# A change to a kernel

A Trainium2 kernel in raw Bass. Each change is traced through the code before it is run; then its result is given, and at the end why.

## The inputs

From the reference program:

~~~python
D_MODEL = 1024
BATCH = 1
SEQ = 512
DEPTH = 2
N_GROUPS = 4
GROUP_WIDTH = D_MODEL // N_GROUPS
D_MIX = N_GROUPS * GROUP_WIDTH
CONV_KERNEL = 31
MLA_HEADS = 4
MLA_NOPE = 64
MLA_ROPE = 32
MLA_V = GROUP_WIDTH // MLA_HEADS
MLA_Q_RANK = 192
MLA_KV_RANK = 128
DIFF_HEADS = 4
DIFF_HALF = GROUP_WIDTH // DIFF_HEADS // 2
DIFF_V = 2 * DIFF_HALF
POOL_WINDOWS = (2, 4, 8, 16)
POOL_GROUPS = len(POOL_WINDOWS)
POOL_CH = GROUP_WIDTH // POOL_GROUPS
REL_BUCKETS = 32
REL_MAX_DIST = 128
MEM_LEN = 256
XA_HEADS = 4
XA_HEAD_DIM = D_MODEL // XA_HEADS
D_FF = 2816
FFN_CONV = 3
QBLK = 128
ROPE_BASE = 10000.0
NEG_INF = -1e30
IN_SIZES = (2 * GROUP_WIDTH,
            MLA_Q_RANK, MLA_KV_RANK, MLA_ROPE,
            GROUP_WIDTH, GROUP_WIDTH, GROUP_WIDTH,
            GROUP_WIDTH)
D_IN = sum(IN_SIZES)
IN_SPLITS = tuple(int(s) for s in np.cumsum(IN_SIZES)[:-1])
kernel_name = 'hybrid_parallel_head_group_block'
~~~

The reference program's inputs, by name, type and shape:

~~~text
x: float32 [1, 512, 1024]
mem: float32 [1, 256, 1024]
positions: int32 [512]
rel_bias: float32 [32, 4]
norm_mix: float32 [2, 1024]
w_in: float32 [2, 1024, 1888]
w_out: float32 [2, 1024, 1024]
conv_dw: float32 [2, 31, 256]
conv_dw_b: float32 [2, 256]
conv_ln_g: float32 [2, 256]
conv_ln_b: float32 [2, 256]
conv_pw: float32 [2, 256, 256]
conv_pw_b: float32 [2, 256]
mla_q_norm: float32 [2, 192]
mla_w_uq: float32 [2, 192, 384]
mla_kv_norm: float32 [2, 128]
mla_w_ukv: float32 [2, 128, 512]
diff_lq1: float32 [2, 32]
diff_lk1: float32 [2, 32]
diff_lq2: float32 [2, 32]
diff_lk2: float32 [2, 32]
diff_subln: float32 [2, 64]
pool_w: float32 [2, 4, 64, 64]
pool_scale: float32 [2, 256]
norm_xa: float32 [2, 1024]
mem_norm: float32 [2, 1024]
xa_wq: float32 [2, 1024, 1024]
xa_wk: float32 [2, 1024, 1024]
xa_wv: float32 [2, 1024, 1024]
xa_wo: float32 [2, 1024, 1024]
norm_ffn: float32 [2, 1024]
ffn_up: float32 [2, 1024, 5632]
ffn_dw: float32 [2, 3, 5632]
ffn_dw_b: float32 [2, 5632]
ffn_down: float32 [2, 2816, 1024]
norm_final: float32 [1024]
~~~

## The kernel

This version passes the check below. Parts that the changes do not touch are left out, as marked.

~~~python
from contextlib import ExitStack
import math
import numpy as np
import concourse.bass as bass
from concourse import mybir
F32 = mybir.dt.float32
F32R = mybir.dt.float32r
BF16 = mybir.dt.bfloat16
I32 = mybir.dt.int32
ACT = mybir.ActivationFunctionType
ALU = mybir.AluOpType
AX = mybir.AxisListType
P = 128
D = 1024
S = 512
L = 2
KT = D // P
GW = 256
# ... lines 19 to 21 left out
M = 256
# ... lines 23 to 27 left out
RING = 6
# ... lines 29 to 31 left out
N_IN, N_WK, N_WV, N_OUT, N_WQ, N_WO, N_UP = 0, 15, 23, 31, 39, 47, 55
GROUP = 8
GROUPS = FT // GROUP
REST = FT - GROUPS * GROUP
N_GROUP = 2 * GROUP + KT
N_LAST = N_UP + GROUPS * N_GROUP
N_END = N_LAST + 2 * REST + KT
GROUP_TILES = [GROUP] * GROUPS + [REST]
# ... lines 40 to 49 left out
for _name, _w in (("ident", P), ("ones", P), ("bones", P), ("pair", P), ("invf", 1), ("phase", 1),
# ... lines 51 to 53 left out
    _n += _w
NCC = _n
SW_UQ0, SW_UQ1, SW_K, SW_V, SW_PW, SW_POOL, NSW = 0, 512, 1024, 1280, 1536, 2048, 2304
# ... lines 57 to 68 stand in the diff
for _i in range(2):
    _at = V_FREED["dve"].index(f"diff{_i}")
    V_FREED["dve"][_at:_at + 2] = [f"sub{_i}", f"diff{_i}"]
NORMS = ("stat_mix", "stat_xa", "stat_ffn")
HEAD_ENDS = {1: "mla0", 3: "mla1", 5: "diff0", 7: "diff1", 8: "xo1", 9: "xo3"}
class Steps:
    def __init__(self, eng, sem):
        self.eng, self.sem, self.base, self.n = eng, sem, 0, 0
    def __call__(self, ins):
        self.n += 1
        ins.then_inc(self.sem, 1)
        self.eng.wait_ge(self.sem, self.base + self.n)
    def enter(self, base):
        self.saved, self.base, self.n = self.n, base, 0
    def leave(self, per, times):
        assert self.n == per, (self.n, per)
        self.n, self.base = self.saved + per * times, 0
def block_program(nc, xT, memT, pos, const, vecs, small, w_first, w_main, w_up, w_down, w_last, out):
    with ExitStack() as ctx:
# ... lines 88 to 98 left out
        def sb(name, shape, dt, at=None):
            size = (2 if dt == BF16 else 4) * int(np.prod(shape[1:]))
            if at is None:
                at = top[0]
                top[0] += (size + 31) // 32 * 32
                assert top[0] <= start + arena_bytes, (name, top[0] - start)
            return nc.alloc_sbuf_tensor_at(name, shape, dt, offset=at), at
        x_sb, _ = sb("x_sb", [P, KT, S], F32)
        a_hi, a_at = sb("a_hi", [P, KT, S], F32R)
        a_lo, _ = sb("a_lo", [P, KT, S], F32R)
        b_hi, bh_at = sb("b_hi", [P, KT, S], F32R)
        b_lo, bl_at = sb("b_lo", [P, KT, S], F32R)
        mask, _ = sb("mask", [P, 4, S], BF16)
        raw, _ = sb("raw", [P, 2, KT * P], F32)
        wh, _ = sb("wh", [P, 2, KT, P], F32R)
        wl, _ = sb("wl", [P, 2, KT, P], F32R)
        cst, _ = sb("cst", [P, NCC], F32)
        vec, _ = sb("vec", [P, NV], F32)
        sw, _ = sb("sw", [P, NSW], F32)
# ... lines 118 to 124 stand in the diff
        rec, _ = sb("rec", [P, 64], F32)
        wgt, _ = sb("wgt", [P, 16], F32)
        xneg, _ = sb("xneg", [P, 16], F32)
        lqk, _ = sb("lqk", [P, 2, 32], F32)
        fvec, _ = sb("fvec", [P, 8], F32)
        lam, _ = sb("lam", [P, 8], F32)
        ering, e_at = sb("ering", [P, RING, S], F32)
        conv_in, ci_at = sb("conv_in", [P, 2, CPAD + S], F32)
        acc, _ = sb("acc", [P, 2, S], F32)
# ... lines 134 to 141 stand in the diff
        vm, _ = sb("vm", [P, 4, GW], F32)
        vc, _ = sb("vc", [P, 4, GW], F32)
        memh, _ = sb("memh", [P, KT, M], F32R, a_at)
        meml, _ = sb("meml", [P, KT, M], F32R, a_at + 8192)
        pt0, _ = sb("pt0", [P, 4, S], F32, a_at + 16384)
        pt1, _ = sb("pt1", [P, 4, S], F32, a_at + 24576)
# ... lines 148 to 154 stand in the diff
        qm01, _ = sb("qm01", [P, 2, S], F32, bh_at + 4 * 2048)
        qm23, _ = sb("qm23", [P, 2, S], F32, bl_at + 4 * 2048)
        vct, _ = sb("vct", [P, 2, S], F32, e_at)
        bias, _ = sb("bias", [P, 4, S], F32, ci_at)
        vx, _ = sb("vx", [P, 2, D], F32, cq_at)
        qx, _ = sb("qx", [P, KT, S], F32, qc_at)
        up, up_at = sb("up", [P, 2, 2 + S], F32, kx_at)
        yy, _ = sb("yy", [P, 2, S], F32, up_at + 4128)
        sg, _ = sb("sg", [P, S], F32, up_at + 4128 + 4096)
# ... lines 164 to 169 stand in the diff
        delta, at = sb("delta", [P, 4], F32, at + 2688)
        lf, at = sb("lf", [P, 8 * 132], F32, at + 64)
# ... lines 172 to 177 left out
        psum = ctx.enter_context(nc.psum_tensor("psum", [P, 8, 512], F32))
        G = [psum[:, 0, :], psum[:, 1, :]]
        SC = [psum[:, 2, :], psum[:, 3, :]]
        TR = [psum[:, 4, :], psum[:, 5, :]]
        V = [psum[:, 6, :], psum[:, 7, :]]
# ... lines 183 to 186 left out
        ident, ones = c("ident", 0, P), c("ones", 0, P)
        in_x, in_c, in_p, in_m = sem("in_x"), sem("in_c"), sem("in_p"), sem("in_m")
        w_load = [sem("w_load0"), sem("w_load1")]
        w_hi, w_lo = sem("w_hi"), sem("w_lo")
        g_full, g_dve, g_act = sem("g_full"), sem("g_freed_by_dve"), sem("g_freed_by_act")
        v_full, v_dve, v_act = sem("v_full"), sem("v_freed_by_dve"), sem("v_freed_by_act")
# ... lines 193 to 210 left out
        y_hi, y_lo = sem("y_hi"), sem("y_lo")
# ... lines 212 to 214 left out
        p_ready, t_full, t_free, pv_done = sem("p_ready"), sem("t_full"), sem("t_free"), sem("pv_done")
        bias_in = [sem(f"bias_in{i}") for i in range(4)]
        sub_sq = sem("sub_squared")
        qk_h, qk_l = sem("diff_qk_hi"), sem("diff_qk_lo")
        terms_in = [sem(f"terms_in{i}") for i in range(3)]
# ... lines 220 to 222 left out
        u_in, y0_in, yc_in, sg_in, act_in, act_hi, act_lo = (
            sem("up_in"), sem("tap0_in"), sem("taps_in"), sem("silu_in"), sem("act_in"), sem("act_hi"),
            sem("act_lo"))
# ... lines 226 to 230 left out
        with nc.Block() as block:
# ... lines 232 to 279 left out
            def _(dve):
# ... lines 281 to 328 left out
                for i in range(4):
                    last = dve.tensor_copy(
# ... lines 331 to 359 left out
            def _(pe):
# ... lines 361 to 365 left out
                def tile(s, par):
                    for g in range(8):
                        pe.wait_ge(ind_in, s * 8 + g + 1)
                        pe.matmul(V[par], lh[:, P * g:P * g + P], ind[:, g % 4, :], start=(g == 0), stop=False)
                        last = pe.matmul(V[par], ll[:, P * g:P * g + P], ind[:, g % 4, :], start=False,
# ... lines 371 to 379 left out
        with nc.Fori(0, L) as layer:
            with nc.Block() as block:
# ... lines 382 to 388 left out
                def g_dve_count(n, phase):
                    return n + 1 if phase == "in" else n + 1 - (N_OUT - N_WK)
                @block.sync
                def _(sp):
                    def load(n, b, src, width=KT * P):
                        sp.wait_ge(w_lo, n - 1)
                        sp.dma_start(raw[:, b, 0:width], src).then_inc(w_load[b], 16)
                    def loads_of(base, count, src, width=KT * P, src_base=0):
# ... lines 397 to 409 stand in the diff
                    sp.dma_start(memf[:], mem_norm).then_inc(memf_in, 16)
# ... lines 411 to 431 stand in the diff
                        loads_of(base, 2 * GROUP, w_up, src_base=2 * GROUP * g)
                        loads_of(base + 2 * GROUP, KT, w_down, src_base=KT * g)
                    loads_of(N_LAST, 2 * REST, w_up, src_base=2 * GROUP * GROUPS)
                    loads_of(N_LAST + 2 * REST, KT, w_last, REST * P)
                    for b in (1, 0):
                        sp.wait_ge(w_lo, N_END - b)
                        sp.dma_start(raw[:, b, :], w_first[layer + 1, b]).then_inc(w_load[b], 16)
                    for b in range(2):
                        sp.wait_ge(w_load[b], ((N_END + 1 - b) // 2) * 16)
                @block.gpsimd
                def _(pool):
                    step = Steps(pool, pool_steps)
                    pool.memset(conv_in[:, :, 0:CPAD], 0.0).then_inc(pads, 1)
                    pool.memset(ud[:, :, 0:PPAD], 0.0).then_inc(pads, 1)
# ... lines 446 to 453 stand in the diff
                        u = ud[:, i, :]
                        step(pool.tensor_tensor(psa[:, 0:526], u[:, 1:527], u[:, 0:526], ALU.add))
                        if i == 0:
                            step(pool.tensor_tensor(psb[64:P, 0:524], psa[64:P, 2:526], psa[64:P, 0:524], ALU.add))
                            wins = ((slice(0, 64), psa, 14), (slice(64, P), psb, 12))
                        else:
                            step(pool.tensor_tensor(psb[:, 0:524], psa[:, 2:526], psa[:, 0:524], ALU.add))
                            step(pool.tensor_tensor(psa[:, 0:520], psb[:, 4:524], psb[:, 0:520], ALU.add))
                            step(pool.tensor_tensor(psb[64:P, 0:512], psa[64:P, 8:520], psa[64:P, 0:512], ALU.add))
                            wins = ((slice(0, 64), psa, 8), (slice(64, P), psb, 0))
                        for rows, win, o in wins:
# ... lines 465 to 469 left out
                            pool.tensor_tensor(u[rows, PPAD:PPAD + S], win[rows, o:o + S], u[rows, PPAD:PPAD + S],
                                               ALU.subtract).then_inc(ud_done, 1)
# ... lines 472 to 487 left out
                def _(act):
# ... lines 489 to 495 left out
                    def v_wait(name):
                        act.wait_ge(v_full, V_AT[name] + 1)
                        return V[V_AT[name] % 2]
                    def v_freed(name):
                        act.wait_ge(v_dve, V_FREED["dve"].index(name) + 1)
                    def split_x(i, norm, gain):
                        n = norm * KT + i
                        act.activation(a_hi[:, i, :], x_sb[:, i, :], ACT.Copy, scale=gain).then_inc(x_hi, 1)
# ... lines 504 to 514 left out
                        act.wait_ge(g_dve, 2 * i + 1)
                        act.activation(sqx[:, i, :], sqx[:, i, :], ACT.Sigmoid).then_inc(gate_out, 1)
                    for n in range(3, 15):
# ... lines 518 to 524 stand in the diff
                            act.activation(sqx[:, 0, :], cq[:, 0, :], ACT.Square).then_inc(cq_sq, 1)
                            act.activation(sqx[0:64, 1, :], cq[0:64, 1, :], ACT.Square).then_inc(cq_sq, 1)
                            act.activation(ssum[:], ckv[:], ACT.Square).then_inc(cq_sq, 1)
# ... lines 528 to 533 left out
                    act.wait_ge(g_full, N_WK)
                    for k in range(KT):
                        act.activation(memh[:, k, :], memf[:, k, :], ACT.Copy, scale=v("g_mem", k)).then_inc(m_hi, 1)
                        if k == 1:
                            ps = v_wait("kr")
                            act.activation(km[64:P, :, :], ps[64:P, :].rearrange("p (o s) -> p o s", o=1)
                                           .broadcast_to([64, 4, S]), ACT.Copy).then_inc(v_act, 1)
                    for h in range(4):
                        act.activation(km[0:64, h, :], v_wait(f"kn{h}")[0:64, :], ACT.Copy).then_inc(v_act, 1)
                    for i in range(2):
                        act.activation(vm[:, 2 * i:2 * i + 2, :], v_wait(f"vm{i}").rearrange("p (t f) -> p t f", t=2),
                                       ACT.Copy).then_inc(v_act, 1)
# ... lines 546 to 548 left out
                    for n in range(N_WK, N_WV):
# ... lines 550 to 552 left out
                        if n == N_WK + 3:
                            act.wait_ge(lam_in, 2)
                            act.activation(lam[:, 2:4], lam[:, 0:2], ACT.Exp).then_inc(lam_e, 1)
                    def exp_map(m):
                        act.wait_ge(s_seen, m + 1)
                        e = ering[:, m % RING, :]
                        act.activation(e, e, ACT.Exp, bias=mins[:, m:m + 1], scale=-1.0,
                                       accum_out=sums[:, m:m + 1]).then_inc(e_done, 1)
                    def head_used(head):
                        if head % 2 == 0 and head < 8:
                            act.wait_ge(pv_done, head // 2 + 1)
                        else:
                            act.wait_ge(v_full, V_AT[HEAD_ENDS[head]] + 1)
                    def evict_pt(u):
                        head, qb = u // 4, u % 4
                        act.wait_ge(t_full, u + 1)
                        if head >= 2:
                            head_used(head - 2)
                        act.activation(pt[head % 2][:, :, qb * P:qb * P + P],
                                       TR[u % 2].rearrange("p (k q) -> p k q", k=4), ACT.Copy).then_inc(t_free, 1)
                    for t in range(37):
                        if t < 16:
                            exp_map(t)
# ... lines 576 to 583 stand in the diff
                                act.wait_ge(v_full, V_AT[f"vx{i // 2 - 1}"] + 1)
# ... lines 585 to 596 stand in the diff
                            for i in range(2):
                                if i == 0:
                                    act.wait_ge(cent, 1)
                                else:
                                    v_freed("ln_mean")
                                act.activation(sqx[:, i, :], acc[:, i, :], ACT.Square).then_inc(cent_sq, 1)
                        if t == 14:
                            act.activation(rtmp[:], v_wait("ln_var"), ACT.Sqrt, bias=c("eps5"),
# ... lines 605 to 607 left out
                                act.wait_ge(cn, i + 1)
                                act.activation(sqx[:, i, :], sqx[:, i, :], ACT.Silu, bias=v("ln_b", i),
                                               scale=v("ln_g", i)).then_inc(silu, 1)
# ... lines 611 to 617 stand in the diff
                        if t in (26, 34):
                            i = t // 8 - 3
                            act.activation(sqx[:, 0, :], v_wait(f"diff{i}"), ACT.Square).then_inc(sub_sq, 1)
# ... lines 621 to 624 left out
                        if t in (28, 36):
                            i = t // 8 - 3
                            v_freed(f"diff{i}")
                            act.activation(b_hi[:, 4 + i, :], sqx[:, 1, :], ACT.Copy).then_inc(y_hi, 1)
# ... lines 629 to 677 left out
                    for g in range(GROUPS + 1):
                        tiles, base, f0 = GROUP_TILES[g], N_UP + g * N_GROUP, g * GROUP
# ... lines 680 to 697 left out
                def _(dve):
                    step = Steps(dve, dve_steps)
                    def lo(n, b=None):
                        b = n % 2 if b is None else b
                        dve.wait_ge(w_hi, n + 1)
                        dve.tensor_tensor(wl[:, b].rearrange("p k m -> p (k m)"), raw[:, b, :],
                                          wh[:, b].rearrange("p k m -> p (k m)").bitcast(F32),
                                          ALU.subtract).then_inc(w_lo, 1)
                    def v_wait(name):
                        dve.wait_ge(v_full, V_AT[name] + 1)
                        return V[V_AT[name] % 2]
                    def own_v(name):
                        dve.wait_ge(v_dve, V_FREED["dve"].index(name) + 1)
                    def inverse(name, roots):
                        dve.wait_ge(root, roots)
                        dve.reciprocal(rbc[:] if name in NORMS else rtmp[:], rtmp[:]).then_inc(v_dve, 1)
                        own_v(name)
                    def scaled(n, dst, b=None):
                        b = n % 2 if b is None else b
                        dve.wait_ge(g_full, n + 1)
                        dve.tensor_tensor(dst, G[b], rbc[:], ALU.mult).then_inc(g_dve, 1)
                    dve.wait_ge(vec_in, 16)
# ... lines 720 to 726 stand in the diff
                        for _ in range(min(count, len(taps))):
                            i, j = taps.pop(0)
                            win, w = conv_in[:, i, j:j + S], v("dw", TAPS * i + j)
                            if j == 0:
                                step(dve.tensor_scalar(acc[:, i, :], win, w, v("conv_b", i), ALU.mult, ALU.add))
                            else:
                                ins = dve.scalar_tensor_tensor(acc[:, i, :], win, w, acc[:, i, :], ALU.mult, ALU.add)
                                if j < TAPS - 1:
                                    step(ins)
                                else:
                                    ins.then_inc(acc_done, 1)
                    def latents(part):
                        if part == 0:
                            inverse("stat_q", 2)
                            for i, rows in enumerate((slice(0, P), slice(0, 64))):
                                g = vec[rows, VCOLS["qn"] + i:VCOLS["qn"] + i + 1]
                                dve.scalar_tensor_tensor(cq[rows, i, :], cq[rows, i, :], g, rtmp[rows, :],
                                                         ALU.mult, ALU.mult).then_inc(qkv_n, 1)
# ... lines 745 to 765 left out
                                step(dve.tensor_tensor(lqk[:, i, :], v("lam", 64 * i, 32), v("lam", 64 * i + 32, 32),
                                                       ALU.mult))
# ... lines 768 to 773 left out
                    def q_head(h):
                        dve.tensor_tensor(qm(h), v_wait(f"uq{h}"), rope[:], ALU.mult).then_inc(v_dve, 1)
                    for k in range(KT):
# ... lines 777 to 779 left out
                        dve.scalar_tensor_tensor(meml[:, k, :], memf[:, k, :], v("g_mem", k),
                                                 memh[:, k, :].bitcast(F32), ALU.mult, ALU.subtract).then_inc(m_lo, 1)
                    convolve(10)
                    for n in range(N_WK, N_WV):
                        lo(n + 2)
                        convolve(1)
                    dve.wait_ge(lam_e, 1)
                    step(dve.scalar_tensor_tensor(lam[:, 4:5], lam[:, 3:4], v("li"), lam[:, 2:3],
                                                  ALU.subtract, ALU.subtract))
                    def negatives(m, add, scale):
                        dve.wait_ge(s_full, m + 1)
                        if m >= RING:
                            old = m - RING
# ... lines 793 to 803 stand in the diff
                            negatives(2 * t - 16, bias[:, u % 4, :], C_DIFF)
                            negatives(2 * t - 15, bias[:, u % 4, :], C_DIFF)
                        if 1 <= t < 17:
# ... lines 807 to 826 stand in the diff
                        if t == 11:
                            ps = v_wait("ln_mean")
                            dve.wait_ge(acc_done, 2)
                            for i in range(2):
                                dve.scalar_tensor_tensor(acc[:, i, :], ps, -1.0 / GW, acc[:, i, :],
                                                         ALU.mult, ALU.add).then_inc(cent if i == 0 else v_dve, 1)
                            own_v("ln_mean")
                        if t == 14:
# ... lines 835 to 841 stand in the diff
                                                         b_hi[:, i, :].bitcast(F32), ALU.add, ALU.subtract).then_inc(v_dve, 1)
                        if t in (10, 18):
                            i = t // 8 - 1
                            dve.wait_ge(y_hi, Y_AT[f"mla{i}"])
                            dve.tensor_tensor(b_lo[:, 2 + i, :], v_wait(f"mla{i}"), b_hi[:, 2 + i, :].bitcast(F32),
                                              ALU.subtract).then_inc(v_dve, 1)
                        if t in (27, 35):
                            i = t // 8 - 3
                            inverse(f"sub{i}", 5 + i)
                            dve.scalar_tensor_tensor(sqx[:, 1, :], V[V_AT[f"diff{i}"] % 2], lam[:, 5:6], rtmp[:],
                                                     ALU.mult, ALU.mult).then_inc(v_dve, 1)
                        if t in (28, 36):
                            i = t // 8 - 3
                            dve.wait_ge(y_hi, Y_AT[f"diff{i}"])
                            dve.tensor_tensor(b_lo[:, 4 + i, :], sqx[:, 1, :], b_hi[:, 4 + i, :].bitcast(F32),
                                              ALU.subtract).then_inc(y_lo, 1)
                    assert not taps
                    def residual(i, n, b=None):
                        b = n % 2 if b is None else b
                        dve.wait_ge(g_full, n + 1)
# ... lines 862 to 924 left out
                    for g in range(GROUPS + 1):
                        tiles, base, f0 = GROUP_TILES[g], N_UP + g * N_GROUP, g * GROUP
# ... lines 927 to 933 left out
                        if g < GROUPS:
# ... lines 935 to 938 left out
                            with dve.Fori(1, KT // 2) as j:
                                for s in range(2):
                                    lo(j * 2 + n + s + 2, (N_UP + s) % 2)
                                    residual(j * 2 + s, j * 2 + n + s, (N_UP + s) % 2)
                    for i in range(KT):
                        n = N_END - KT + i
                        if i < KT - 2:
                            lo(n + 2)
                        residual(i, n)
# ... lines 948 to 967 stand in the diff
                                gemm(j * 2 + base + s, (base + s) % 2, his, los, tokens, free, tiles)
                    def bank(name, first=True):
                        i = V_AT[name]
                        if first and i >= 2:
                            before, owner = V_USES[i - 2]
                            pe.wait_ge(v_dve if owner == "dve" else v_act, V_FREED[owner].index(before) + 1)
                        return V[i % 2]
                    def product(name, *pairs, rows=slice(0, P), cols=slice(0, S)):
                        ps = bank(name)
                        for i, (lhs, rhs) in enumerate(pairs):
                            last = pe.matmul(ps[rows, cols], lhs, rhs, start=(i == 0), stop=(i == len(pairs) - 1))
                        last.then_inc(v_full, 1)
# ... lines 980 to 999 left out
                    for i in range(2):
                        ps = bank(f"vm{i}")
                        for t in range(2):
                            kb = 2 * i + t
                            last = pe.matmul(ps[:, GW * t:GW * t + GW], ckv[:, kb * P:kb * P + P], sw[:, SW_V:SW_V + GW],
                                             start=True, stop=True)
                        last.then_inc(v_full, 1)
                    for i in range(2):
                        ps = bank(f"vc{i}")
                        for kb in range(4):
                            last = pe.transpose(ps[:, P * kb:P * kb + P], vct[:, i, kb * P:kb * P + P], ident)
                        last.then_inc(v_full, 1)
                    gemm(15, 1, memh, meml, M, "in", ready=lambda i: pe.wait_ge(m_lo, i + 1))
                    gemm(16, 0, memh, meml, M, "in")
# ... lines 1014 to 1017 left out
                    def turn(u, e):
                        pe.wait_ge(p_ready, u + 1)
# ... lines 1020 to 1026 stand in the diff
                        pe.wait_ge(t_free, 4 * head + 4)
                        ps = bank(name, first=(h % 2 == 0))
                        for kb in range(4):
# ... lines 1030 to 1035 stand in the diff
                        if t < 16:
                            h, qb = t // 4, t % 4
                            bank_seen(t)
                            pe.matmul(SC[t % 2], qm(h)[:, qb * P:qb * P + P], km[:, h, :], start=True,
                                      stop=True).then_inc(s_full, 1)
# ... lines 1041 to 1060 stand in the diff
                                for k in range(2):
# ... lines 1062 to 1069 stand in the diff
                            weighted({9: 0, 10: 1, 17: 2, 18: 3}[t], f"mla{t // 8 - 1}", vm)
                        if t == 11:
                            pe.wait_ge(acc_done, 2)
                            product("ln_mean", (ones, acc[:, 0, :]), (ones, acc[:, 1, :]))
# ... lines 1074 to 1098 stand in the diff
                        product(name, (ones, ssum[:]))
                    gemm(N_WQ, 1, a_hi, a_lo, free="wq", ready=lambda i: pe.wait_ge(x_lo, i + 1))
                    norm_sum("stat_xa", KT)
                    gemm(N_WQ + 1, 0, a_hi, a_lo, free="wq")
                    gemms(N_WQ, KT, a_hi, a_lo, S, "wq", lead=2)
                    for t in range(11):
                        if t < 8:
# ... lines 1106 to 1111 left out
                            for q in range(2):
                                at = (2 * qp + q) * P
                                for i in range(2):
                                    last = pe.matmul(SC[t % 2][:, M * q:M * q + M], qx[:, 2 * h + i, at:at + P],
                                                     kx[:, 2 * h + i, :], start=(i == 0), stop=(i == 1))
                            last.then_inc(s_full, 1)
                        if 2 <= t < 10:
                            u = t - 2
                            pe.wait_ge(p_ready, 32 + u + 1)
                            pe.wait_ge(t_free, 32 + u - 1)
                            for q in range(2):
                                for m in range(2):
                                    last = pe.transpose(TR[u % 2][:, M * m + P * q:M * m + P * q + P],
                                                        ering[:, u % 4, M * q + P * m:M * q + P * m + P], ident)
                            last.then_inc(t_full, 1)
                        if t >= 4 and t % 2 == 0:
                            h = t // 2 - 2
                            pe.wait_ge(t_free, 32 + 2 * h + 2)
                            for i in range(2):
                                product(f"xo{2 * h + i}", *[(vx[:, m, GW * h + P * i:GW * h + P * i + P],
                                                             pt[h % 2][:, m, :]) for m in range(2)])
                    gemm(N_WO, 1, b_hi, b_lo, free="wo",
                         ready=lambda i: pe.wait_ge(v_dve, V_FREED["dve"].index(f"xo{i}") + 1))
                    gemm(N_WO + 1, 0, b_hi, b_lo, free="wo")
                    gemms(N_WO, KT, b_hi, b_lo, S, "wo", lead=2)
                    for g in range(GROUPS + 1):
                        tiles, base = GROUP_TILES[g], N_UP + g * N_GROUP
                        if g == 0:
                            gemm(base, 1, a_hi, a_lo, free="up", ready=lambda i: pe.wait_ge(x_lo, KT + i + 1))
# ... lines 1141 to 1149 stand in the diff
            @block.tensor
            def _(pe):
                pe.matmul(V[0], ones, ssum[:], start=True, stop=True).then_inc(v_full, 1)
            @block.scalar
            def _(act):
                act.wait_ge(v_full, 1)
                act.activation(rtmp[:], V[0], ACT.Sqrt, bias=c("eps6"), scale=1.0 / D).then_inc(root, 1)
            @block.vector
            def _(dve):
# ... lines 1159 to 1161 left out
                for k in range(KT):
                    dve.scalar_tensor_tensor(x_sb[:, k, :], x_sb[:, k, :], v("g_next", k), rbc[:],
                                             ALU.mult, ALU.mult).then_inc(x_up, 1)
            @block.sync
            def _(sp):
                for k in range(KT):
                    sp.wait_ge(x_up, k + 1)
                    sp.dma_start(out[:, k, :], x_sb[:, k, :]).then_inc(out_done, 16)
# ... lines 1170 to 1176 left out
def _layout(inputs):
# ... lines 1178 to 1180 left out
    main, up, down, last, small, vecs = [], [], [], [], [], []
    for l in range(L):
        w = f["w_in"][l]
        a, g, cq, ckv, kr, qc, kc, vc, ud = np.split(w, [256, 512, 704, 832, 864, 1120, 1376, 1632], 1)
# ... lines 1185 to 1217 left out
        parts = {
# ... lines 1219 to 1225 left out
            "lam": np.tile(np.concatenate([f["diff_lq1"][l], f["diff_lk1"][l], f["diff_lq2"][l],
# ... lines 1227 to 1280 left out
~~~

## The check

Each version is built for the chip and then run in the instruction-level simulator with its race detector on. The run must end, and the outputs must be finite and agree with the reference within bounds. A version can fail by a data race, a semaphore race, a deadlock, NaN or inf, wrong values, a read of memory that it has not written, or a refusal by the build. The simulator fills memory that was never written with NaN and refuses most reads of bytes that still belong to an earlier tile.

## Change 1, to the kernel above

~~~diff
--- before.py
+++ after.py
@@ -57,12 +57,13 @@
 V_USES = ([("stat_mix", "dve"), ("stat_q", "dve"), ("stat_kv", "dve"), ("kr", "act"), ("uq0", "dve"),
            ("uq1", "dve"), ("uq2", "dve"), ("uq3", "dve")] + [(f"kn{h}", "act") for h in range(4)] +
           [("vm0", "act"), ("vm1", "act"), ("vc0", "act"), ("vc1", "act"), ("pool0", "dve"),
-           ("pool1", "dve"), ("vx0", "act"), ("vx1", "act"), ("mla0", "dve"), ("ln_mean", "dve"),
-           ("vx2", "act"), ("ln_var", "dve"), ("vx3", "act"), ("mla1", "dve"), ("pw0", "dve"),
-           ("pw1", "dve"), ("diff0", "dve"), ("sub0", "dve"), ("diff1", "dve"), ("sub1", "dve"),
+           ("pool1", "dve"), ("vx0", "act"), ("vx1", "act"), ("vx2", "act"), ("vx3", "act"),
+           ("mla0", "dve"), ("ln_mean", "dve"), ("ln_var", "dve"), ("pw0", "dve"), ("pw1", "dve"),
+           ("mla1", "dve"), ("diff0", "dve"), ("sub0", "dve"), ("diff1", "dve"), ("sub1", "dve"),
            ("stat_xa", "dve")] +
           [(f"xo{i}", "dve") for i in range(8)] + [("stat_ffn", "dve")])
-Y_ORDER = {6: "pool0", 7: "pool1", 2: "mla0", 3: "mla1", 0: "pw0", 1: "pw1", 4: "diff0", 5: "diff1"}
+Y_ORDER = {6: "pool0", 7: "pool1", 2: "mla0", 0: "pw0", 1: "pw1", 3: "mla1", 4: "diff0", 5: "diff1"}
+Y_TILES = list(Y_ORDER)
 Y_AT = {name: i + 1 for i, name in enumerate(Y_ORDER.values())}
 V_AT = {name: i for i, (name, _) in enumerate(V_USES)}
 V_FREED = {owner: [n for n, o in V_USES if o == owner] for owner in ("dve", "act")}
@@ -118,7 +119,7 @@
         rbc, _ = sb("rbc", [P, S], F32)
         rtmp, _ = sb("rtmp", [P, S], F32)
         rope, _ = sb("rope", [P, S], F32)
-        ssum, _ = sb("ssum", [P, S], F32)
+        ssum, ssum_at = sb("ssum", [P, S], F32)
         sqx, _ = sb("sqx", [P, 2, S], F32)
         mins, _ = sb("mins", [P, 48], F32)
         sums, _ = sb("sums", [P, 64], F32)
@@ -134,8 +135,7 @@
         cq, cq_at = sb("cq", [P, 2, S], F32)
         ud, _ = sb("ud", [P, 2, PPAD + S], F32)
         ckv, _ = sb("ckv", [P, S], F32)
-        qkc, qc_at = sb("qkc", [P, 4, S], F32)
-        qk_hi, _ = sb("qk_hi", [P, 4, S], F32R)
+        qk, qc_at = sb("qk", [P, 8, S], F32R)
         km, km_at = sb("km", [P, 4, S], F32)
         kx, kx_at = sb("kx", [P, KT, M], F32)
         vxt, _ = sb("vxt", [P, 2, M], F32)
@@ -148,7 +148,7 @@
         pt = [pt0, pt1]
         psa, _ = sb("psa", [P, 528], F32, a_at + 24576)
         psb, _ = sb("psb", [P, 528], F32, a_at + 24576 + 2112)
-        qk_lo, _ = sb("qk_lo", [P, 4, S], F32R, qc_at)
+        qkf, _ = sb("qkf", [P, 8, S], F32, qc_at)
         terms = [sb("terms0", [P, 4, S], F32R, a_at)[0], sb("terms1", [P, 4, S], F32R, a_at + 8192)[0],
                  sb("terms2", [P, 4, S], F32R, km_at)[0]]
         memf, _ = sb("memf", [P, KT, M], F32, bh_at)
@@ -164,6 +164,7 @@
         prod, _ = sb("prod", [P, S], F32, up_at + 4128 + 6144)
         def qm(h):
             return (qm01 if h < 2 else qm23)[:, h % 2, :]
+        diag, _ = sb("diag", [P, 4, P], F32, ssum_at)
         mem0, _ = sb("mem0", [P, KT, M], F32, qc_at)
         posi, at = sb("posi", [P, S + P + 4 + 16], I32, bh_at)
         posf, at = sb("posf", [P, S + P + 4 + 16], F32, bh_at + 2688)
@@ -397,13 +398,12 @@
                         with sp.Fori(0, count // 2) as j:
                             for s in range(2):
                                 load(j * 2 + base + s, (base + s) % 2, src[layer, j * 2 + src_base + s], width)
-                    def load_terms(h):
-                        for m in range(2):
+                    def load_terms(h, maps=(0, 1)):
+                        for m in maps:
                             src = slice(64 * (h % 2) + 32 * m, 64 * (h % 2) + 32 * m + 32)
-                            for i, (q, k) in enumerate(((qk_hi, qk_hi), (qk_lo, qk_hi), (qk_hi, qk_lo))):
-                                dst = terms[h % 3][32 * i:32 * i + 32]
-                                sp.dma_start(dst[:, m, :].bitcast(F32), q[src, h // 2, :].bitcast(F32)).then_inc(terms_in[h % 3], 16)
-                                sp.dma_start(dst[:, 2 + m, :].bitcast(F32), k[src, 2 + h // 2, :].bitcast(F32)).then_inc(terms_in[h % 3], 16)
+                            for i, (q, k) in enumerate(((2, 4), (0, 4), (2, 6))):
+                                sp.dma_start(terms[h % 3][32 * i:32 * i + 32, m:m + 3:2, :].bitcast(F32),
+                                             qkf[src, q + h // 2:k + h // 2 + 1:k - q, :]).then_inc(terms_in[h % 3], 16)
                     sp.dma_start(vec[:], vecs[layer]).then_inc(vec_in, 16)
                     loads_of(2, 2, w_main, src_base=2)
                     sp.dma_start(sw[:], small[layer]).then_inc(sw_in, 16)
@@ -411,21 +411,22 @@
                     loads_of(4, 12, w_main, src_base=4)
                     loads_of(16, 16, w_main, src_base=16)
                     load(32, 0, w_main[layer, 32])
+                    sp.wait_ge(qk_l, 4)
+                    sp.wait_ge(g_full, N_OUT)
+                    load_terms(0)
+                    load_terms(1)
                     sp.wait_ge(cn, 2)
                     for u in range(16):
                         if u >= 4:
                             sp.wait_ge(s_seen, 16 + 2 * (u - 4) + 2)
                         sp.dma_start(bias[:, u % 4, :], btab[u // 4, u % 4]).then_inc(bias_in[u % 4], 16)
                         if u == 3:
-                            sp.wait_ge(qk_l, 4)
-                            sp.wait_ge(g_full, N_OUT)
-                            load_terms(0)
-                            load_terms(1)
                             sp.wait_ge(s_full, 16)
                             load_terms(2)
-                        if u == 7:
+                        if u == 8:
                             sp.wait_ge(s_full, 24)
-                            load_terms(3)
+                        if u in (8, 9):
+                            load_terms(3, (u - 8,))
                     loads_of(33, N_UP - 33, w_main, src_base=33)
                     for g in range(GROUPS):
                         base = N_UP + g * N_GROUP
@@ -446,8 +447,8 @@
                     pool.wait_ge(pads, 2)
                     for i in range(4):
                         pool.wait_ge(qk_h, i + 1)
-                        pool.tensor_tensor(qk_lo[:, i, :], qkc[:, i, :], qk_hi[:, i, :].bitcast(F32),
-                                           ALU.subtract).then_inc(qk_l, 1)
+                        src, upper = ((0, 2), (1, 3), (6, 4), (7, 5))[i]
+                        pool.tensor_tensor(qk[:, src, :], qkf[:, src, :], qkf[:, upper, :], ALU.subtract).then_inc(qk_l, 1)
                     pool.wait_ge(g_full, N_WK)
                     for i in range(2):
                         pool.wait_ge(g_dve, 14 + i)
@@ -518,7 +519,8 @@
                         hi(n + 2)
                         if n >= 8 and n < 12:
                             act.wait_ge(g_dve, n)
-                            act.activation(qk_hi[:, n - 8, :], qkc[:, n - 8, :], ACT.Copy).then_inc(qk_h, 1)
+                            src, dst = ((0, 2), (1, 3), (6, 4), (7, 5))[n - 8]
+                            act.activation(qk[:, dst, :], qkf[:, src, :], ACT.Copy).then_inc(qk_h, 1)
                         if n == 7:
                             act.wait_ge(glu_done, 2)
                             act.wait_ge(g_dve, 7)
@@ -576,8 +578,8 @@
                         elif t < 32:
                             exp_map(2 * t - 16)
                             exp_map(2 * t - 15)
-                        if t < 16 and t % 2 == 0:
-                            i = t // 2
+                        if t < 8:
+                            i = t
                             hi(N_WV + i + 2)
                             act.wait_ge(g_full, N_WV + i + 1)
                             if i >= 2:
@@ -585,12 +587,12 @@
                             act.activation(vxt[:, i % 2, :], G[(N_WV + i) % 2][:, 0:M], ACT.Copy).then_inc(g_act, 1)
                         if 2 <= t < 34:
                             evict_pt(t - 2)
-                        if t in (4, 8, 12, 16):
-                            g = t // 4 - 1
+                        if t in (2, 4, 6, 8):
+                            g = t // 2 - 1
                             act.activation(vx[:, :, GW * g:GW * g + GW],
                                            v_wait(f"vx{g}").rearrange("p (m f) -> p m f", m=2), ACT.Copy).then_inc(v_act, 1)
-                        if t in (2, 3):
-                            i = t - 2
+                        if t in (0, 1):
+                            i = t
                             act.activation(b_hi[:, 6 + i, :], v_wait(f"pool{i}"), ACT.Copy,
                                            scale=v("pscale", i)).then_inc(y_hi, 1)
                         if t == 11:
@@ -611,7 +613,7 @@
                         if t in (10, 18):
                             i = t // 8 - 1
                             act.activation(b_hi[:, 2 + i, :], v_wait(f"mla{i}"), ACT.Copy).then_inc(y_hi, 1)
-                        if t == 19:
+                        if t == 16:
                             for i in range(2):
                                 act.activation(b_hi[:, i, :], v_wait(f"pw{i}"), ACT.Identity,
                                                bias=v("pw_b", i)).then_inc(y_hi, 1)
@@ -720,7 +722,7 @@
                     lo(0)
                     lo(1)
                     places = [sqx[:, 0, :], conv_in[:, 0, CPAD:], sqx[:, 1, :], conv_in[:, 1, CPAD:],
-                              cq[:, 0, :], cq[:, 1, :], ckv[:], qkc[:, 0, :], qkc[:, 1, :], qkc[:, 2, :], qkc[:, 3, :],
+                              cq[:, 0, :], cq[:, 1, :], ckv[:], qkf[:, 0, :], qkf[:, 1, :], qkf[:, 6, :], qkf[:, 7, :],
                               vct[:, 0, :], vct[:, 1, :], ud[:, 0, PPAD:], ud[:, 1, PPAD:]]
                     taps = [(i, j) for i in range(2) for j in range(TAPS)]
                     def convolve(count):
@@ -793,11 +795,15 @@
                             dve.wait_ge(t_full, (old if old < 16 else 16 + (old - 16) // 2) + 1)
                         dve.tensor_tensor_reduce(ering[:, m % RING, :], SC[m % 2], add, -scale, 3e38, ALU.add, ALU.min,
                                                  mins[:, m:m + 1]).then_inc(s_seen, 1)
+                    def weights(u, inv):
+                        if u >= 4:
+                            dve.wait_ge(t_full, u - 3)
+                        dve.tensor_scalar(diag[:, u % 4, :], ident, inv, None, ALU.mult).then_inc(p_ready, 1)
                     for t in range(37):
                         if t < 16:
                             negatives(t, mask[:, t % 4, :], C_MLA)
-                            if t % 2 == 0:
-                                lo(N_WV + t // 2 + 2)
+                            if t < 8:
+                                lo(N_WV + t + 2)
                         elif t < 32:
                             u = t - 16
                             dve.wait_ge(bias_in[u % 4], u // 4 * 16 + 16)
@@ -807,20 +813,20 @@
                             m = t - 1
                             dve.wait_ge(e_done, m + 1)
                             step(dve.reciprocal(rec[:, m:m + 1], sums[:, m:m + 1]))
-                            e = ering[:, m % RING, :]
-                            dve.tensor_scalar(e, e, rec[:, m:m + 1], None, ALU.mult).then_inc(p_ready, 1)
+                            weights(m, rec[:, m:m + 1])
                         elif 17 <= t < 33:
                             u, k = t - 17, 2 * t - 18
                             dve.wait_ge(e_done, k + 2)
                             e0, e1 = ering[:, k % RING, :], ering[:, (k + 1) % RING, :]
                             step(dve.reciprocal(rec[:, k:k + 2], sums[:, k:k + 2]))
-                            dve.tensor_scalar(wgt[:, u:u + 1], rec[:, k + 1:k + 2], lam[:, 4:5], None, ALU.mult)
-                            step(dve.tensor_scalar(e0, e0, rec[:, k:k + 1], None, ALU.mult))
-                            dve.scalar_tensor_tensor(e0, e1, wgt[:, u:u + 1], e0, ALU.mult, ALU.add).then_inc(p_ready, 1)
+                            step(dve.scalar_tensor_tensor(wgt[:, u:u + 1], rec[:, k + 1:k + 2], lam[:, 4:5],
+                                                          sums[:, k:k + 1], ALU.mult, ALU.mult))
+                            dve.scalar_tensor_tensor(e0, e1, wgt[:, u:u + 1], e0, ALU.mult, ALU.add)
+                            weights(16 + u, rec[:, k:k + 1])
                         if t <= 10:
-                            convolve(2)
-                        if t in (2, 3):
-                            i = t - 2
+                            convolve(1 if t < 8 else 3)
+                        if t in (0, 1):
+                            i = t
                             dve.wait_ge(y_hi, Y_AT[f"pool{i}"])
                             dve.scalar_tensor_tensor(b_lo[:, 6 + i, :], v_wait(f"pool{i}"), v("pscale", i),
                                                      b_hi[:, 6 + i, :].bitcast(F32), ALU.mult, ALU.subtract).then_inc(v_dve, 1)
@@ -835,7 +841,7 @@
                             inverse("ln_var", 4)
                             for i in range(2):
                                 dve.tensor_tensor(sqx[:, i, :], acc[:, i, :], rtmp[:], ALU.mult).then_inc(cn, 1)
-                        if t == 19:
+                        if t == 16:
                             for i in range(2):
                                 dve.wait_ge(y_hi, Y_AT[f"pw{i}"])
                                 dve.scalar_tensor_tensor(b_lo[:, i, :], v_wait(f"pw{i}"), v("pw_b", i),
@@ -948,20 +954,22 @@
                         split_x(i, 2, v("g_next", i))
                 @block.tensor
                 def _(pe):
-                    def gemm(n, b, his, los, tokens=S, free=None, tiles=range(KT), ready=None):
-                        pe.wait_ge(w_lo, n + 1)
+                    def gemm(n, b, his, los, tokens=S, free=None, tiles=range(KT), ready=None, begin=True, end=True):
+                        if begin:
+                            pe.wait_ge(w_lo, n + 1)
                         if free:
                             g_free(pe, n, free)
                         tiles = list(tiles)
                         for i, k in enumerate(tiles):
                             if ready:
-                                ready(i)
+                                ready(k)
                             out_ap = G[b][:, 0:tokens]
-                            pe.matmul(out_ap, wh[:, b, k, :], his[:, k, :], start=(i == 0), stop=False)
+                            pe.matmul(out_ap, wh[:, b, k, :], his[:, k, :], start=(begin and i == 0), stop=False)
                             pe.matmul(out_ap, wh[:, b, k, :], los[:, k, :], start=False, stop=False)
                             last = pe.matmul(out_ap, wl[:, b, k, :], his[:, k, :], start=False,
-                                             stop=(i == len(tiles) - 1))
-                        last.then_inc(g_full, 1)
+                                             stop=(end and i == len(tiles) - 1))
+                        if end:
+                            last.then_inc(g_full, 1)
                     def gemms(base, count, his, los, tokens, free, tiles=range(KT), lead=0):
                         with pe.Fori(lead // 2, count // 2) as j:
                             for s in range(2):
@@ -1020,7 +1028,8 @@
                         if u >= 2:
                             pe.wait_ge(t_free, u - 1)
                         for kb in range(4):
-                            last = pe.transpose(TR[u % 2][:, P * kb:P * kb + P], e[:, P * kb:P * kb + P], ident)
+                            last = pe.matmul(TR[u % 2][:, P * kb:P * kb + P], e[:, P * kb:P * kb + P], diag[:, u % 4, :],
+                                             start=True, stop=True)
                         last.then_inc(t_full, 1)
                     def weighted(head, name, vals):
                         h = head % 4
@@ -1030,6 +1039,23 @@
                             last = pe.matmul(ps[64 * (h % 2):64 * (h % 2) + 64, :], vals[:, kb, 64 * h:64 * h + 64],
                                              pt[head % 2][:, kb, :], start=(kb == 0), stop=(kb == 3))
                         last.then_inc(pv_done if h % 2 == 0 else v_full, 1)
+                    def weighted_tile(u):
+                        head, qb = 4 + u // 4, u % 4
+                        h = head % 4
+                        pe.wait_ge(t_free, 16 + u + 1)
+                        ps = bank(f"diff{h // 2}", first=(u % 8 == 0))
+                        for kb in range(4):
+                            last = pe.matmul(ps[64 * (h % 2):64 * (h % 2) + 64, qb * P:qb * P + P],
+                                             vc[:, kb, 64 * h:64 * h + 64],
+                                             pt[head % 2][:, kb, qb * P:qb * P + P], start=(kb == 0), stop=(kb == 3))
+                        if qb == 3:
+                            last.then_inc(pv_done if h % 2 == 0 else v_full, 1)
+                    def y_ready(k):
+                        name = Y_ORDER[k]
+                        if name.startswith("diff"):
+                            pe.wait_ge(y_lo, Y_AT[name] - 6)
+                        else:
+                            pe.wait_ge(v_dve, V_FREED["dve"].index(name) + 1)
                     pe.wait_ge(v_act, V_FREED["act"].index("vc1") + 1)
                     pe.wait_ge(v_dve, V_FREED["dve"].index("uq3") + 1)
                     for t in range(36):
@@ -1041,20 +1067,20 @@
                         elif t < 32:
                             h, qb = t // 4 - 4, t % 4
                             if qb == 0:
-                                pe.wait_ge(terms_in[h % 3], (h // 3 + 1) * 12 * 16)
+                                pe.wait_ge(terms_in[h % 3], (h // 3 + 1) * 6 * 16)
                             for m in range(2):
                                 k = 2 * t - 16 + m
                                 bank_seen(k)
                                 pe.matmul(SC[k % 2], terms[h % 3][0:96, m, qb * P:qb * P + P],
                                           terms[h % 3][0:96, 2 + m, :], start=True, stop=True).then_inc(s_full, 1)
-                        if t < 16 and t % 2 == 0:
-                            n = N_WV + t // 2
+                        if t < 8:
+                            n = N_WV + t
                             gemm(n, n % 2, memh, meml, M, "act")
                         if 2 <= t < 34:
                             m = t - 2 if t < 18 else 2 * t - 20
                             turn(t - 2, ering[:, m % RING, :])
-                        if t in (4, 8, 12, 16):
-                            g = t // 4 - 1
+                        if t in (2, 4, 6, 8):
+                            g = t // 2 - 1
                             pe.wait_ge(g_act, 8 + 2 * g + 2)
                             ps = bank(f"vx{g}")
                             for m in range(2):
@@ -1062,8 +1088,8 @@
                                     last = pe.transpose(ps[:, GW * m + P * k:GW * m + P * k + P],
                                                         vxt[:, k, P * m:P * m + P], ident)
                             last.then_inc(v_full, 1)
-                        if t in (2, 3):
-                            i = t - 2
+                        if t in (0, 1):
+                            i = t
                             pe.wait_ge(ud_done, 2 * i + 2)
                             product(f"pool{i}", (sw[:, SW_POOL + P * i:SW_POOL + P * i + P], ud[:, i, PPAD:]))
                         if t in (9, 10, 17, 18):
@@ -1074,25 +1100,23 @@
                         if t == 14:
                             pe.wait_ge(cent_sq, 2)
                             product("ln_var", (ones, sqx[:, 0, :]), (ones, sqx[:, 1, :]))
-                        if t == 19:
+                        if t == 16:
                             pe.wait_ge(silu, 2)
                             for i in range(2):
                                 product(f"pw{i}", *[(sw[:, SW_PW + GW * k + P * i:SW_PW + GW * k + P * i + P],
                                                      sqx[:, k, :]) for k in range(2)])
-                        if t in (22, 26, 30, 34):
-                            weighted(t // 4 - 1, f"diff{(t - 22) // 8}", vc)
+                        if 19 <= t < 35:
+                            weighted_tile(t - 19)
+                        if t == 34:
+                            gemm(N_OUT, 1, b_hi, b_lo, free="act", tiles=Y_TILES[0:3], ready=y_ready, end=False)
                         if t in (27, 35):
                             i = t // 8 - 3
                             pe.wait_ge(sub_sq, i + 1)
                             product(f"sub{i}", (c("bones", 0, P), sqx[:, 0, :]))
-                    def y_ready(i):
-                        name = list(Y_ORDER.values())[i]
-                        if name.startswith("diff"):
-                            pe.wait_ge(y_lo, i - 5)
-                        else:
-                            pe.wait_ge(v_dve, V_FREED["dve"].index(name) + 1)
-                    gemm(N_OUT, 1, b_hi, b_lo, free="act", tiles=Y_ORDER, ready=y_ready)
-                    gemm(N_OUT + 1, 0, b_hi, b_lo, free="act")
+                    gemm(N_OUT, 1, b_hi, b_lo, tiles=Y_TILES[3:7], ready=y_ready, begin=False, end=False)
+                    gemm(N_OUT + 1, 0, b_hi, b_lo, free="act", tiles=Y_TILES[0:7], end=False)
+                    gemm(N_OUT, 1, b_hi, b_lo, tiles=Y_TILES[7:], ready=y_ready, begin=False)
+                    gemm(N_OUT + 1, 0, b_hi, b_lo, tiles=Y_TILES[7:], begin=False)
                     gemms(N_OUT, KT, b_hi, b_lo, S, "out", lead=2)
                     def norm_sum(name, n):
                         pe.wait_ge(ss_in, n)
@@ -1141,9 +1165,11 @@
                             norm_sum("stat_ffn", 2 * KT)
                             gemm(base + 1, 0, a_hi, a_lo, free="up")
                         gemms(base, 2 * tiles, a_hi, a_lo, S, "up", lead=2 * int(g == 0))
-                        gemm(base + 2 * tiles, 1, b_hi, b_lo, free="down", tiles=range(tiles),
-                             ready=lambda i: pe.wait_ge(act_lo, g * GROUP + i + 1))
-                        gemm(base + 2 * tiles + 1, 0, b_hi, b_lo, free="down", tiles=range(tiles))
+                        n = base + 2 * tiles
+                        for part, begin in ((range(tiles - 1), True), (range(tiles - 1, tiles), False)):
+                            for s in range(2):
+                                gemm(n + s, 1 - s, b_hi, b_lo, free="down" if begin else None, tiles=part,
+                                     ready=lambda k: pe.wait_ge(act_lo, g * GROUP + k + 1), begin=begin, end=not begin)
                         gemms(base + 2 * tiles, KT, b_hi, b_lo, S, "down", tiles=range(tiles), lead=2)
             nc.all_engine_barrier(sems_to_clear=all_sems)
         with nc.Block() as block:
~~~

### Trace

1. Hunks in order.
 - `V_USES`, `Y_ORDER`, `Y_TILES`: new order of V banks and output tiles.
 - `ssum_at`, `diag` [P,4,P] on `ssum`; `qk`/`qkf` [P,8,S] replace `qkc`, `qk_hi`, `qk_lo`.
 - `load_terms`: 3 DMAs per map, both sides in one; loads moved ahead of the bias loop; head 3 split over u 8 and 9.
 - Pool, ACT and `places`: new `qk` indices.
 - ACT/DVE/PE: w_v tiles at t 0..7, vx at 2,4,6,8, pool at 0,1, pw at 16.
 - `weights`: DVE writes diagonal tiles; `turn` multiplies by them.
 - `gemm` gets `begin`/`end`; `weighted_tile` replaces `weighted` for diff heads; N_OUT and down gemms split.

2. `diag` size: 4*128*4 = 2048 bytes, the size of `ssum` (512*4). Is `ssum` live then? Its printed earlier use is the stat_kv square, before the attention loop; the later use is `stat_xa`, after N_OUT. The first `diag` write is at DVE t=1, the last read at PE t=33. The later writer lies in left-out lines, but its residual input needs N_OUT's `g_full`, which PE gives after t=33.

3. `diag` slots. u=4 waits `t_full >= 1`, so turn 0 has finished with slot 0; u=31 waits 28, turn 27, slot 3. `p_ready` rises once per u: 32 in total, matching `32 + u + 1` later. The out matmul gives e.T @ diag, so column q is scaled by inv[q]. Each of the four matmuls writes its own 128 columns of one bank with start and stop true; nothing accumulates, so cleared bits are harmless.

4. Diff weights: wgt = rec1*lam*sum0; e0 becomes e0 + e1*wgt; times rec0 gives e0*rec0 + e1*rec1*lam. This agrees with the old formula. The Trainium skill ("VectorE: DVE Perf Modes") demands a semaphore for a same-engine read-after-write; `step` covers `rec` and `wgt`, and the diagonal does not read e0. PE's read of e0 follows `p_ready`, raised by the following DVE instruction on that strict FIFO queue.

5. `qk` layout. q: source 0,1, high 2,3, low left in 0,1. k: source 6,7, high 4,5, low in 6,7. For h//2=1, triple (2,6) slices 3:8:4 = 3,7: q high, k low. (0,4) gives 1,5: q low, k high. Destination m:m+3:2 is m, m+2. DMAs per head: 2*3 = 6, and PE waits 6*16, then 12*16 for head 3. Head 3 refills terms0 after `s_full` 24, when head 0's 8 maps are past 16. Correct.

6. First trips of the V chain. The order is vc0, vc1, pool0, pool1, vx0..vx3, mla0. PE t=0 pool0 waits for vc0's release; t=1 pool1 for vc1; t=2 vx0 for pool0, released at DVE t=0; t=4 vx1 for pool1. At ACT t=2 tile i=2 waits for vx0, which PE issues at its t=2 from `vxt` tiles 0 and 1, ready at ACT t=0,1. No cycle appears.

7. Middle trips. mla0 (t=9,10) needs vx2; ln_mean (11) needs vx3; ln_var (14) needs mla0, released at DVE t=10; pw0, pw1 (16) need ln_mean and ln_var; mla1 (17) needs pw0, released at DVE t=16. DVE at t=16 needs `s_full` 18, raised by PE at the start of t=16, so it moves on. The trip at which ACT issues the Silu is left out, so that wait stays undecided.

8. Diff chain. The order is diff0, sub0, diff1, sub1. `19 <= t < 35` runs `weighted_tile(t - 19)`: u=0 at t=19 opens diff0 (needs pw1, released at t=16), and u=7 at t=26 raises `v_full` for it. At t=27, u=8 and `first=(u % 8 == 0)` is true, so `bank("diff1")` is called with i-2 = diff0. Where is diff0 released relative to this wait?

9. `V_FREED["dve"]` is rewritten so that sub0 precedes diff0. The wait therefore needs both increments. DVE makes them in its own t=27: `inverse(f"sub{i}", 5 + i)` first waits `root >= 5`, then raises `v_dve` for sub0, and only after that the `scalar_tensor_tensor` reading `V[V_AT["diff0"] % 2]` raises it for diff0.

10. What produces root 5? Printed roots 2 and 4 belong to stat_q and ln_var, so 5 belongs to sub0. The ACT lines between the `t in (26, 34)` and `t in (28, 36)` blocks are left out, but root 5 is the square root of sub0's statistic, whose data exists only after PE's `product("sub0", ...)`. In PE's t=27 that product stands in `if t in (27, 35)`, which follows `if 19 <= t < 35: weighted_tile(t - 19)` in program order.

11. The loop thus closes: PE at t=27 waits in tile 8 for diff0's `v_dve`; DVE waits for root 5; ACT waits for sub0's `v_full`; PE raises that only after tile 8. Can another `v_dve` increment fill the count? DVE issues in order and is held in `inverse`, and its later releases come behind it. The old loop opened diff1 at t=30, three trips after sub0, which kept this clear. `first` is skipped only for u not 0 or 8.

12. Remaining places. `pt` reuse: head 6 evicts from ACT t=26 after `pv_done` 3, raised by tile 3 at PE t=22; this holds. The split gemm keeps one `g_full` per tile, and `Y_AT["diff0"] - 6` is 1. In the down split both banks stay open in different G banks, so neither clears the other's bits. These come after t=27 anyway.

13. Ranking: the wait cycle of steps 8 to 11 is independent of timing and met in layer 0. No earlier race or build refusal was found in the printed code. The expected outcome is that PE, DVE and ACT stop at t=27 of the attention loop, with diff1's first tile waiting on a release that depends on sub0 behind it.

Verdict before the run: it deadlocks (chance of passing: 3 in 100).

### Result

The version read memory that it had not written, or went out of bounds.

~~~text
RuntimeError: Attempt to read data for sbuf tensor qkf_92 (id: 50) accessed memory that's potentially conflicting with
  - qk_80 (line 106, 
~~~

## Trying a fix

The message refuses a read of `qkf_92`, id 50, whose bytes conflict with `qk_80`, made at line 106, the `return` in `sb`; it is cut there. Change 1 allocates `qkf` over `qk` at `qc_at`. DVE writes `qkf`, ACT writes the high half through `qk[:, dst, :]`, then Pool reads it as `qkf[:, upper, :]`. The `load_terms` DMAs likewise read highs and lows written as `qk`. The reading instruction is likely Pool's. A repair needs one allocation with an F32 view of it; changing the declaration covers every such place and keeps the layout. Hidden behind this, steps 8 to 11 name a separate wait cycle: at t=27 `weighted_tile(8)` precedes the `sub0` product. That product has to come first.

~~~diff
--- before.py
+++ after.py
@@ -149,5 +149,5 @@
         psa, _ = sb("psa", [P, 528], F32, a_at + 24576)
         psb, _ = sb("psb", [P, 528], F32, a_at + 24576 + 2112)
-        qkf, _ = sb("qkf", [P, 8, S], F32, qc_at)
+        qkf = qk[:].bitcast(F32)
         terms = [sb("terms0", [P, 4, S], F32R, a_at)[0], sb("terms1", [P, 4, S], F32R, a_at + 8192)[0],
                  sb("terms2", [P, 4, S], F32R, km_at)[0]]
@@ -1106,12 +1106,12 @@
                                 product(f"pw{i}", *[(sw[:, SW_PW + GW * k + P * i:SW_PW + GW * k + P * i + P],
                                                      sqx[:, k, :]) for k in range(2)])
+                        if t in (27, 35):
+                            i = t // 8 - 3
+                            pe.wait_ge(sub_sq, i + 1)
+                            product(f"sub{i}", (c("bones", 0, P), sqx[:, 0, :]))
                         if 19 <= t < 35:
                             weighted_tile(t - 19)
                         if t == 34:
                             gemm(N_OUT, 1, b_hi, b_lo, free="act", tiles=Y_TILES[0:3], ready=y_ready, end=False)
-                        if t in (27, 35):
-                            i = t // 8 - 3
-                            pe.wait_ge(sub_sq, i + 1)
-                            product(f"sub{i}", (c("bones", 0, P), sqx[:, 0, :]))
                     gemm(N_OUT, 1, b_hi, b_lo, tiles=Y_TILES[3:7], ready=y_ready, begin=False, end=False)
                     gemm(N_OUT + 1, 0, b_hi, b_lo, free="act", tiles=Y_TILES[0:7], end=False)
~~~

Reads and writes now name one allocation, and the space and indices stay. With `sub0` issued before tile 8, DVE can release `diff0`; `sub0` needs only `mla1` freed and `sub_sq` 1, both available, and the `v_full` order stays that of `V_USES`. Risks are slicing the bitcast view, the left-out trips of the root and of Silu, the `ssum` overlay, and `e0` being covered only by the later `p_ready`. A pass is more likely than not. Chance of passing: 77 in 100.

The patched version passed the check.

The run confirms that the two hunks together pass; the patched version was not run on a chip, and neither hunk was tested alone. The `qkf` view quiets the check while bytes, addresses and waits stay the same. Moving the `sub0` product cures the separate wait cycle without extra order, since tile 8 needs that product anyway. No part of the change is given up, but PE still waits at t=27 for `diff0`'s release before it issues the scores of t=28.

## Why change 1 failed

The deciding rule comes from the check and the message: in this simulator most reads must go through the allocation that last wrote the bytes. In the passing kernel `qk_lo` also lay on `qkc`, but slots were read under the name that wrote them, and `qk_hi` had its own space. From the code, Pool waits on `qk_h` and the DMAs on `qk_l`, so a chip would read the intended bytes here: only the checker objects.

The trace in hindsight. Step 5 checked slots, strides and counts of the `load_terms` reads and ended "Correct". Step 1 had listed both names, but no step asked under which name each slot was last written. The allocation at `qc_at`, the ACT write to `qk` and the Pool read of `qkf` are printed, and the stated check refuses such a read. Step 13's expected outcome and the verdict are therefore false: the run did not stop at t=27 in a deadlock, but earlier, at a refused read. Its search had named only races and build refusals, and this fault is neither.

The cycle in steps 8 to 11 stands when recounted. The failing run did not reach it, because the split of q and k comes before the attention loop. The patched version lacks it: at t=27 the `sub0` product now stands before tile 8. No run showed the cycle alone, so it rests on the printed order and on root 5 coming from `sub0`'s statistic, whose ACT line is left out. On a chip that separate fault would likely hang the failing version.

To carry over. When a change lays a second allocated tensor over live bytes, for another dtype or for any other reason, list for each slot the name of its last writer and of each reader. Correct addresses and semaphores alone do not satisfy this simulator's ownership check.
